# A change to a kernel

A Trainium2 kernel in Tile. Each change is traced through the code before it is run; then its result is given, and at the end why.

## The inputs

From the reference program:

~~~python
D_MODEL = 1024
BATCH = 1
SEQ = 1024
DEPTH = 2
D_INNER = 2 * D_MODEL
D_MLSTM = D_INNER // 2
D_RET = D_INNER - D_MLSTM
N_HEADS_MLSTM = 4
N_HEADS_RET = 4
HD_M = D_MLSTM // N_HEADS_MLSTM
HD_R = D_RET // N_HEADS_RET
CONV_K = 4
CHUNK = 64
EPS = 1e-6
ROPE_BASE = 10000.0
D_IN_PROJ = 5 * D_MLSTM + 2 * N_HEADS_MLSTM + 4 * D_RET
kernel_name = 'hybrid_mlstm_retention_parallel_heads'
_drawn_inputs = setup_inputs
def setup_inputs(seed: int = 0) -> dict:
    key = jax.random.key(seed)
    ks = jax.random.split(key, 16)
    f32 = jnp.float32
    x = jax.random.normal(ks[0], (BATCH, SEQ, D_MODEL), f32)
    c = jax.random.normal(ks[1], (BATCH, D_MODEL), f32)
    offset = jax.random.randint(ks[2], (BATCH, 1), 0, 4096, dtype=jnp.int32)
    positions = offset + jnp.arange(SEQ, dtype=jnp.int32)[None, :]
    w_ada = jax.random.normal(ks[3], (DEPTH, D_MODEL, 3 * D_MODEL), f32) * (0.5 * D_MODEL ** -0.5)
    b_ada = jax.random.normal(ks[4], (DEPTH, 3 * D_MODEL), f32) * 0.02
    norm_g = 1.0 + 0.02 * jax.random.normal(ks[5], (DEPTH, D_MODEL), f32)
    w_in = jax.random.normal(ks[6], (DEPTH, D_MODEL, D_IN_PROJ), f32) * (D_MODEL ** -0.5)
    conv_w = jax.random.normal(ks[7], (DEPTH, CONV_K, 2 * D_MLSTM), f32) * (CONV_K ** -0.5)
    conv_b = jax.random.normal(ks[8], (DEPTH, 2 * D_MLSTM), f32) * 0.02
    b_igate = jax.random.normal(ks[9], (DEPTH, N_HEADS_MLSTM), f32) * 0.1
    b_fgate = (jnp.linspace(3.0, 6.0, N_HEADS_MLSTM, dtype=f32)[None, :]
               + 0.1 * jax.random.normal(ks[10], (DEPTH, N_HEADS_MLSTM), f32))
    gn_m = 1.0 + 0.02 * jax.random.normal(ks[11], (DEPTH, D_MLSTM), f32)
    gn_r = 1.0 + 0.02 * jax.random.normal(ks[12], (DEPTH, D_RET), f32)
    w_out = jax.random.normal(ks[13], (DEPTH, D_INNER, D_MODEL), f32) * (D_INNER ** -0.5)
    final_g = 1.0 + 0.02 * jax.random.normal(ks[14], (D_MODEL,), f32)
    return {'x': x, 'c': c, 'positions': positions, 'w_ada': w_ada, 'b_ada': b_ada,
            'norm_g': norm_g, 'w_in': w_in, 'conv_w': conv_w, 'conv_b': conv_b,
            'b_igate': b_igate, 'b_fgate': b_fgate, 'gn_m': gn_m, 'gn_r': gn_r,
            'w_out': w_out, 'final_g': final_g}
def setup_inputs(seed=0):
    import zlib
    import numpy as np
    out = dict(_drawn_inputs(seed))
    spreads = {}
    factors = {'norm_g': 6.316,
     'conv_b': 64.0,
     'b_igate': 200.0,
     'gn_m': 22.254,
     'gn_r': 8.0,
     'final_g': 24.489}
    for name, (base, spread) in spreads.items():
        noise = np.random.default_rng([zlib.crc32(name.encode()), seed]).standard_normal(out[name].shape)
        drawn = base * np.exp(spread * noise) if base else spread * noise
        out[name] = __import__('jax').numpy.asarray(drawn.astype(out[name].dtype))
    for name, factor in factors.items():
        out[name] = (out[name] * factor).astype(out[name].dtype)
    return out
~~~

## The kernel

This version passes the check below. Parts that the changes do not touch are left out, as marked.

~~~python
import math
from contextlib import ExitStack
import numpy as np
import concourse.bass as bass
import concourse.tile as tile
from concourse import mybir
from concourse.masks import make_identity
from concourse._compat import with_exitstack
F32 = mybir.dt.float32
F32R = mybir.dt.float32r
I32 = mybir.dt.int32
AF = mybir.ActivationFunctionType
# ... lines 13 to 15 left out
P = 128
D = 1024
T = 1024
DEPTH = 2
HD = 256
NH = 4
KT = D // P
HALF = 512
CH = 256
NCH = T // CH
EPS = 1e-6
OFF_MQ, OFF_MK, OFF_MV, OFF_MO, OFF_MZ, OFF_I = 0, 1024, 2048, 3072, 4096, 5120
OFF_RQ, OFF_RK, OFF_RV, OFF_RZ = 5128, 6152, 7176, 8200
MAG_Q = 1.5 * 2.0 ** 17
MAG_I = 1.5 * 2.0 ** 23
BIG = 1e30
GAMMA = [1.0 - 2.0 ** (-5.0 - h) for h in range(NH)]
# ... lines 33 to 42 left out
        for tt in range(2):
# ... lines 44 to 55 left out
def tile_hybrid_trunk(ctx, tc, x, c, positions, w_ada, b_ada, norm_g, w_in, conv_w, conv_b,
                      b_igate, b_fgate, gn_m, gn_r, w_out, final_g, consts, out):
    nc = tc.nc
    V, A, G, PE, Q = nc.vector, nc.scalar, nc.gpsimd, nc.tensor, nc.sync
    x = x[0]
    out = out[0]
    cst = ctx.enter_context(tc.tile_pool(name="cst", bufs=1))
    big = ctx.enter_context(tc.tile_pool(name="big", bufs=60))
    wrk = ctx.enter_context(tc.tile_pool(name="wrk", bufs=2))
    dpool = ctx.enter_context(tc.tile_pool(name="dram", bufs=1, space=DRAM))
    pp = ctx.enter_context(tc.tile_pool(name="pp", bufs=2, space=PSUM))
    pa = ctx.enter_context(tc.tile_pool(name="pa", bufs=4, space=PSUM))
    uid = [0]
# ... lines 69 to 71 left out
    def bt(dt=F32, n=512):
        return big.tile([P, n], dt, tag="b", name=nm("b"))
    def wt(tag, n, bufs, dt=F32):
        return wrk.tile([P, n], dt, tag=tag, bufs=bufs, name=nm(tag))
    def ps_a():
        return pa.tile([P, 512], F32, tag="a", name=nm("pa"))
    def ps_p():
# ... lines 79 to 84 stand in the diff
        PE.matmul(o, lt[1], rt[0], start=False, stop=stop)
    ident = cst.tile([P, P], F32, tag="ident", name="ident")
    make_identity(nc, ident)
    ones = cst.tile([P, P], F32, tag="ones", name="ones")
    V.memset(ones, 1.0)
    mhalf = cst.tile([P, 4], F32, tag="mhalf", name="mhalf")
# ... lines 91 to 98 left out
    ydr = [[[dpool.tile([2, P, HALF], F32, name=f"ydr{l}_{h}_{i}") for i in range(2)] for h in range(8)]
           for l in range(DEPTH)]
    mdr = [dpool.tile([NH, T], F32, name=f"mdr{l}") for l in range(DEPTH)]
    cols, gsh = [], []
# ... lines 103 to 110 left out
        pt = ps_a()
# ... lines 112 to 120 left out
    for l in range(DEPTH):
        cols.append(load_cols(l))
        gsh.append(cst.tile([P, 2, KT], F32, tag=f"gsh{l}", name=f"gsh{l}"))
# ... lines 124 to 127 left out
    pt = ps_a()
    PE.transpose(pt[:, 0:8], crow[0:8, :], ident[0:8, 0:8])
    cact = cst.tile([P, KT], F32, tag="cact", name="cact")
# ... lines 131 to 133 left out
    V.tensor_scalar(cact, cact, 0.5, None, ALU.mult)
    def finish_gsh(l, k, psh, psc):
        cl = cols[l][0]
        V.tensor_tensor(gsh[l][:, 1, k:k + 1], psh, cl[:, 104 + k:105 + k], ALU.add)
# ... lines 138 to 155 stand in the diff
        for k in range(KT):
            raw = wt("raw", 512, 3)
            Q.dma_start(raw, w_ada[l, k * P:(k + 1) * P, c0:c0 + 512])
            if k == 0:
                V.tensor_scalar(acc, raw, cact[:, 0:1], None, ALU.mult)
# ... lines 161 to 209 stand in the diff
        for p in range(KT // kk):
            raw = wt("raw", 512, 3)
            Q.dma_start(raw.rearrange("p (a b) -> p a b", a=kk),
                        src[p * kk * P:(p + 1) * kk * P, c0:c0 + n].rearrange("(a p) b -> p a b", p=P))
            wH, wL = wt("wH", 512, 5, F32R), wt("wL", 512, 5, F32R)
            A.copy(wH, raw)
            G.tensor_tensor(wL, raw, f(wH), ALU.subtract)
# ... lines 217 to 229 stand in the diff
        for i in range(2):
            pi = wt("acc", 512, 4, I32)
            Q.dma_start(pi, positions[0:1, i * HALF:(i + 1) * HALF].to_broadcast([P, HALF]))
            ang = wt("th", 512, 4)
# ... lines 234 to 237 left out
            a2 = ang
# ... lines 239 to 250 left out
            for which, sh in ((1, 0.0), (0, 0.25)):
                tmp = bt()
                if sh:
                    V.tensor_scalar(turn, turn, sh, None, ALU.add)
                V.tensor_scalar(rnd, turn, MAG_I, -MAG_I, ALU.add, ALU.add)
                V.tensor_tensor(tmp, turn, rnd, ALU.subtract)
# ... lines 257 to 263 stand in the diff
        r3 = raw.rearrange("p (k g) -> p k g", k=KT)
        gH, gL = wt("wgH", KT * 36, 1, F32R), wt("wgL", KT * 36, 1, F32R)
        V.memset(f(gH), 0.0)
        V.memset(f(gL), 0.0)
        gH3 = gH.rearrange("p (k g) -> p k g", k=KT)
        gL3 = gL.rearrange("p (k g) -> p k g", k=KT)
# ... lines 270 to 307 stand in the diff
            V.tensor_tensor_scan(mx[0:4], on4[0:4], uh[0:4], prev.get("mx", 0.0), ALU.mult, ALU.max)
            Q.dma_start(mdr[l][:, half * HALF:(half + 1) * HALF], mx[0:4])
            V.tensor_copy(T4[64:68], mx[0:4])
# ... lines 311 to 316 stand in the diff
            V.tensor_copy(C4[:, half * 4:(half + 1) * 4],
                          pt.rearrange("p (t k h) -> p t k h", t=4, k=4)[:, :, :, 0:4])
        ME = wt("ME", 16, 1)
        M4 = ME.rearrange("p (h j) -> p h j", h=4)
# ... lines 321 to 323 left out
        eul4 = eul.rearrange("p (h t o) -> p h t o", h=4, o=2)
        V.memset(eul, 0.0)
        A.activation(eul4[:, :, :, 0], C4[:, :, 1, :].rearrange("p t h -> p h t"), AF.Exp)
        eH, eL = wt("eH", 64, 1, F32R), wt("eL", 64, 1, F32R)
# ... lines 328 to 330 left out
        em3 = em.rearrange("p (h t) -> p h t", h=4)
# ... lines 332 to 335 left out
        wi = wd[:, 0:24].rearrange("p (h j t) -> p h j t", h=4, j=3)
        we = wd[:, 24:48].rearrange("p (h j t) -> p h j t", h=4, j=3)
        dc = wd[:, 48:56].rearrange("p (h j) -> p h j", h=4)
        for h in range(NH):
            me = M4[:, h, 0:3].unsqueeze(2).to_broadcast([P, 3, 2])
            V.tensor_tensor(wi[:, h], me, C4[:, 2:8, 2, h].rearrange("p (j t) -> p j t", t=2), ALU.subtract)
# ... lines 342 to 372 stand in the diff
                j = half * 2 + jj
                for tt in range(2):
                    o = pt[:, jj * 512 + tt * HD:jj * 512 + (tt + 1) * HD]
# ... lines 376 to 381 stand in the diff
                for tt in range(2):
                    o = pt[:, jj * 512 + tt * HD:jj * 512 + (tt + 1) * HD]
                    if ml:
                        s = gt["eul4"][:, h, 2 * j + tt, 0:1]
                    else:
                        s = kc[:, C_GS + 2 * h + tt:C_GS + 2 * h + tt + 1]
                    A.activation(vH3[:, tt, 0:HD], o, AF.Copy, scale=s)
                    V.scalar_tensor_tensor(vL3[:, tt, 0:HD], o, s, f(vH3[:, tt, 0:HD]), ALU.mult, ALU.subtract)
                if ml:
                    for dst, src in ((vH3, gt["eH"]), (vL3, gt["eL"])):
# ... lines 392 to 398 stand in the diff
    def conv_silu(l, hg, which, m, pt):
        cl = cols[l][0]
        ct = which * 8 + hg * 2 + m
        for half in range(2):
            lo = half * HALF
            acc = wt("acc", 512, 4)
            A.activation(acc, pt[:, lo:lo + HALF], AF.Identity, bias=cl[:, 8 + ct:9 + ct],
                         scale=cl[:, 24 + 48 + ct:25 + 48 + ct])
            for d in range(1, 4):
                wcol = cl[:, 24 + 16 * (3 - d) + ct:25 + 16 * (3 - d) + ct]
                s = d if half == 0 else 0
                V.scalar_tensor_tensor(acc[:, s:], pt[:, lo + s - d:lo + HALF - d], wcol, acc[:, s:], ALU.mult, ALU.add)
            th = wt("th", 512, 4)
            A.activation(th, acc, AF.Tanh, scale=0.5)
# ... lines 413 to 418 stand in the diff
                continue
            if kt[j] is None:
                kH, kL = bt(F32R), bt(F32R)
                kt[j] = (kH.rearrange("p (a b) -> p a b", a=2), kL.rearrange("p (a b) -> p a b", a=2))
            pt = ps_a()
            for tt in range(2):
                PE.transpose(pt[:, tt * P:(tt + 1) * P], src[:, jj * CH + tt * P:jj * CH + (tt + 1) * P], ident)
            p3 = pt[:, 0:CH].rearrange("p (a b) -> p a b", a=2)
            dH, dL = kt[j][0][:, :, m * P:(m + 1) * P], kt[j][1][:, :, m * P:(m + 1) * P]
            if ml:
                kw = wt("mx", 516, 4)[:, 0:CH]
                k3 = kw.rearrange("p (a b) -> p a b", a=2)
                V.tensor_tensor(k3, p3, gt["we"][:, h, j, :].unsqueeze(2).to_broadcast([P, 2, P]), ALU.mult)
                split_to((dH, dL), k3)
            else:
# ... lines 434 to 454 stand in the diff
            s, u = wt("acc", 512, 4), wt("acc", 512, 4)
# ... lines 456 to 462 stand in the diff
            a, b = wt("th", 512, 4), wt("th", 512, 4)
            V.tensor_tensor(a, p1[:, sl], sinT[half], ALU.mult)
            V.tensor_tensor(b, p1[:, sl], cosT[half], ALU.mult)
            V.tensor_tensor(s, s, a, ALU.subtract)
            V.tensor_tensor(u, u, b, ALU.add)
            for m, src in ((0, s), (1, u)):
                t2 = (bt(F32R), bt(F32R))
# ... lines 470 to 483 stand in the diff
                Q.dma_start(mc, mdr[l][h:h + 1, j * CH:(j + 1) * CH].to_broadcast([P, CH]))
                dm = wt("mx", 516, 4)[:, 0:384]
                G.affine_select(dm[:, 0:256], mc, [[1, 256]], ALU.is_ge, BIG, base=0, channel_multiplier=-1)
                G.affine_select(dm[:, 256:384], mc[:, 128:256], [[1, 128]], ALU.is_ge, BIG, base=0, channel_multiplier=-1)
                for tt, sl in ((0, slice(0, 256)), (1, slice(256, 384))):
                    A.activation(dm[:, sl], dm[:, sl], AF.Exp, scale=-1.0, bias=gt["C4"][:, 2 * j + tt, 0, h:h + 1])
                dmat = dm
# ... lines 491 to 514 stand in the diff
                if j > 0:
                    pi = ps_a()
                    for dt in range(2):
                        qq = qT[dt][half]
                        mm3(pi[:, 0:W], (qq[0][:, ts], qq[1][:, ts]), (state[0][:, dt, 0:W], state[1][:, dt, 0:W]),
# ... lines 520 to 547 stand in the diff
                    else:
                        A.copy(nd3[:, tt, 0:W], po[:, 0:W])
# ... lines 550 to 557 stand in the diff
            for tt in range(2):
                V.bn_stats(st6[:, 6 * tt:6 * tt + 6], src[tt])
                V.bn_aggr(mv3[:, tt, :], st6[:, 6 * tt:6 * tt + 6])
            va = wt("va", 2, 2)
            rs = wt("rsd", 2, 2)
            if ml:
# ... lines 564 to 566 left out
                V.tensor_tensor(q, q, gt["em3"][:, h, 2 * j:2 * j + 2], ALU.max)
# ... lines 568 to 571 left out
                G.tensor_tensor(rs, va, mhalf[:, 0:2], ALU.pow)
                V.tensor_tensor(rs, rs, q, ALU.mult)
            else:
                V.tensor_tensor(va, mv3[:, :, 1], kc[:, C_EPS + 2 * h:C_EPS + 2 * h + 2], ALU.add)
# ... lines 576 to 585 stand in the diff
                    PE.transpose(py[:, ct * CH + tt * P:ct * CH + (tt + 1) * P], n3[:, tt, ct * P:(ct + 1) * P], ident)
            y = wt("th", 512, 4)
            for ct in range(2):
                V.scalar_tensor_tensor(y[:, ct * CH:(ct + 1) * CH], py[:, ct * CH:(ct + 1) * CH], gn_col(l, hg, ct),
# ... lines 590 to 596 stand in the diff
        else:
            banks = [ps_a() for _ in range(4)]
        for k in range(16):
            raw = wt("raw", 512, 3)
            Q.dma_start(raw, w_out[l, k * P:(k + 1) * P, cc * 512:(cc + 1) * 512])
            wH, wL = wt("wH", 512, 5, F32R), wt("wL", 512, 5, F32R)
            split_to((wH, wL), raw)
            if yT[half][k] is None:
                yr = wt("acc", 512, 4)
                Q.dma_start(yr, ydr[l][k // 2][half][k % 2])
                y2 = (bt(F32R), bt(F32R))
                split_to(y2, yr)
                yT[half][k] = y2
            yH, yL = yT[half][k]
# ... lines 611 to 616 stand in the diff
            srcx = x[row * P:(row + 1) * P] if l == 0 else xdr[row]
            Q.dma_start(xr, srcx[:, cc * 512:(cc + 1) * 512])
            tmp = wt("th", 512, 4)
            V.tensor_tensor(tmp, banks[tt], gb[cc], ALU.mult)
            V.tensor_tensor(xr, xr, tmp, ALU.add)
            if l < DEPTH - 1:
                Q.dma_start(xdr[row][:, cc * 512:(cc + 1) * 512], xr)
            A.activation(tmp, xr, AF.Square, accum_out=ss[tt][:, cc:cc + 1])
            xnew[tt][cc] = xr
    def row_rstd(ss, tag):
        s = cst.tile([P, 4], F32, tag=tag, bufs=2, name=nm("s"))
        for tt in range(4):
            V.tensor_tensor(s[:, tt:tt + 1], ss[tt][:, 0:1], ss[tt][:, 1:2], ALU.add)
        rs = cst.tile([P, 4], F32, tag=tag + "r", bufs=2, name=nm("rs"))
# ... lines 631 to 637 stand in the diff
        for tt in range(4):
            row = half * 4 + tt
            for cc in range(2):
                xr = bt()
                Q.dma_start(xr, x[row * P:(row + 1) * P, cc * 512:(cc + 1) * 512])
# ... lines 643 to 660 stand in the diff
                    for i in range(2):
# ... lines 662 to 680 stand in the diff
            fg = []
            for cc in range(2):
                t = bt()
                Q.dma_start(t, final_g[cc * 512:(cc + 1) * 512].unsqueeze(0).to_broadcast([P, 512]))
                fg.append(t)
        for half in range(2):
# ... lines 687 to 702 stand in the diff
_OUTS = [((1, T, D), 'float32')]
def kernel(**inputs):
    import numpy as _np
    import concourse.bacc as _bacc
# ... lines 707 to 709 left out
    for name in _INS:
        a = _np.ascontiguousarray(inputs[name])
        arrays[f"in_{name}_dram"] = a
        args.append(nc.dram_tensor(f"in_{name}_dram", a.shape, mybir.dt.from_np(a.dtype), kind="ExternalInput").ap())
    a = shape_constants()
    arrays["in_consts_dram"] = a
    args.append(nc.dram_tensor("in_consts_dram", a.shape, mybir.dt.from_np(a.dtype), kind="ExternalInput").ap())
    for i, (shape, dtype) in enumerate(_OUTS):
        dt = mybir.dt.from_np(_np.dtype(dtype))
        args.append(nc.dram_tensor(f"out_{i}_dram", shape, dt, kind="ExternalOutput").ap())
# ... lines 720 to 724 left out
~~~

## The check

Each version is built for the chip and then run in the instruction-level simulator with its race detector on. The run must end, and the outputs must be finite and agree with the reference within bounds. A version can fail by a data race, a semaphore race, a deadlock, NaN or inf, wrong values, a read of memory that it has not written, or a refusal by the build. The simulator fills memory that was never written with NaN and refuses most reads of bytes that still belong to an earlier tile. Tile gives a tile its slot at its first write; tiles of one tag take their slots in the order in which the code first writes them, while other ready work may be reordered; a deadlock over slots is found when the kernel is built.

## Change 1, to the kernel above

~~~diff
--- before.py
+++ after.py
@@ -79,6 +79,28 @@
         return pp.tile([P, 1024], F32, tag="p", name=nm("pp"))
     def f(ap):
         return ap.bitcast(F32)
+    clock = [0]
+    pending = []
+    def launch(gen, delay=0):
+        uid[0] += 1
+        pending.append([clock[0] + delay, uid[0], gen])
+    def tick():
+        clock[0] += 1
+        while True:
+            due = [p for p in pending if p[0] <= clock[0]]
+            if not due:
+                return
+            p = min(due, key=lambda q: (q[0], q[1]))
+            try:
+                p[0] = clock[0] + next(p[2])
+            except StopIteration:
+                pending.remove(p)
+    def drain():
+        while pending:
+            tick()
+    def run_units(gen):
+        for _ in gen:
+            tick()
     def mm3(o, lt, rt, start, stop):
         PE.matmul(o, lt[0], rt[0], start=start, stop=False)
         PE.matmul(o, lt[0], rt[1], start=False, stop=False)
@@ -138,18 +160,27 @@
         t1 = wt("sm1", 1, 2)
         V.scalar_tensor_tensor(t1, psc, 1.0, cl[:, 112 + k:113 + k], ALU.add, ALU.add)
         V.tensor_tensor(gsh[l][:, 0, k:k + 1], t1, cl[:, k:k + 1], ALU.mult)
-    def ada_columns_pe(l, k):
+    def ada_columns_first(l, k):
+        acc = wt("acc", 512, 4)
+        a2 = acc[:, 0:2 * P]
+        a3 = a2.rearrange("p (w b) -> p w b", w=2)
+        for part in range(4):
+            raw = bt()
+            r4 = raw.rearrange("p (a w b) -> p a w b", a=2, w=2)
+            for which in range(2):
+                Q.dma_start(r4[:, :, which, :], w_ada[l, part * 256:(part + 1) * 256,
+                                                      which * D + k * P:which * D + (k + 1) * P]
+                            .rearrange("(a p) b -> p a b", p=P))
+            for a in range(2):
+                kk = part * 2 + a
+                rr = raw[:, a * 256:(a + 1) * 256]
+                if kk == 0:
+                    V.tensor_scalar(a2, rr, cact[:, 0:1], None, ALU.mult)
+                else:
+                    V.scalar_tensor_tensor(a2, rr, cact[:, kk:kk + 1], a2, ALU.mult, ALU.add)
         pt = ps_a()
         for which in range(2):
-            for part in range(2):
-                raw = bt()
-                r3 = raw.rearrange("p (a b) -> p a b", a=4)
-                Q.dma_start(r3, w_ada[l, part * 512:(part + 1) * 512, which * D + k * P:which * D + (k + 1) * P]
-                            .rearrange("(a p) b -> p a b", p=P))
-                for a in range(4):
-                    kk = part * 4 + a
-                    PE.matmul(pt[:, which:which + 1], r3[:, a, :], cact[:, kk:kk + 1],
-                              start=kk == 0, stop=kk == 7)
+            PE.matmul(pt[:, which:which + 1], a2[:, which * P:(which + 1) * P], ones[:, 0:1], start=True, stop=True)
         finish_gsh(l, k, pt[:, 0:1], pt[:, 1:2])
     def ada_rows(l, c0):
         acc = wt("acc", 512, 4)
@@ -161,49 +192,46 @@
             else:
                 V.scalar_tensor_tensor(acc, raw, cact[:, k:k + 1], acc, ALU.mult, ALU.add)
         return acc
-    def ada_columns_dve(l):
-        for half in range(2):
+    def ada_columns_later(l):
+        for half in range(2):
+            accs = []
+            for which in range(2):
+                accs.append(ada_rows(l, which * D + half * 512))
+                yield 6
             pt = ps_a()
             for which in range(2):
-                acc = ada_rows(l, which * D + half * 512)
                 for i in range(4):
-                    PE.matmul(pt[:, which * 4 + i:which * 4 + i + 1], acc[:, i * P:(i + 1) * P], ones[:, 0:1],
+                    PE.matmul(pt[:, which * 4 + i:which * 4 + i + 1], accs[which][:, i * P:(i + 1) * P], ones[:, 0:1],
                               start=True, stop=True)
             for i in range(4):
                 finish_gsh(l, half * 4 + i, pt[:, i:i + 1], pt[:, 4 + i:5 + i])
-    def gate_rows(l):
-        res = []
+            yield 1
+    def gate_rows(l, res):
         for half in range(2):
             acc = ada_rows(l, 2 * D + half * 512)
             brow = wt("th", 512, 4)
             Q.dma_start(brow[0:1, :], b_ada[l, 2 * D + half * 512:2 * D + (half + 1) * 512].unsqueeze(0))
+            yield 5
             pt = ps_a()
             PE.matmul(pt, ones, acc, start=True, stop=False)
             PE.matmul(pt, ones[0:1, :], brow[0:1, :], start=False, stop=True)
             g = bt()
             V.tensor_copy(g, pt)
             res.append(g)
-        return res
-    def rstd_cols(ss, n):
-        ms = wt("ms", 4, 2)
-        V.tensor_scalar(ms[:, 0:n], ss, 1.0 / D, EPS, ALU.mult, ALU.add)
-        rs = wt("rs", 4, 2)
-        G.tensor_tensor(rs[:, 0:n], ms[:, 0:n], mhalf[:, 0:n], ALU.pow)
-        return rs
-    def norm_half(l, xt, sst, hT, half):
+    def norm_scale(xt, sst):
         for tt in range(4):
             for cc in range(2):
                 V.tensor_scalar(xt[tt][cc], xt[tt][cc], sst[tt], None, ALU.mult)
-        for k in range(KT):
-            pt = ps_a()
-            for tt in range(4):
-                PE.transpose(pt[:, tt * P:(tt + 1) * P], xt[tt][k // 4][:, (k % 4) * P:(k % 4 + 1) * P], ident)
-            hf = wt("acc", 512, 4)
-            V.tensor_scalar(hf, pt, gsh[l][:, 0, k:k + 1], gsh[l][:, 1, k:k + 1], ALU.mult, ALU.add)
-            hH, hL = bt(F32R), bt(F32R)
-            A.copy(hH, hf)
-            G.tensor_tensor(hL, hf, f(hH), ALU.subtract)
-            hT[k][half] = (hH, hL)
+    def norm_tile(l, xt, hT, half, k):
+        pt = ps_a()
+        for tt in range(4):
+            PE.transpose(pt[:, tt * P:(tt + 1) * P], xt[tt][k // 4][:, (k % 4) * P:(k % 4 + 1) * P], ident)
+        hf = wt("acc", 512, 4)
+        V.tensor_scalar(hf, pt, gsh[l][:, 0, k:k + 1], gsh[l][:, 1, k:k + 1], ALU.mult, ALU.add)
+        hH, hL = bt(F32R), bt(F32R)
+        A.copy(hH, hf)
+        G.tensor_tensor(hL, hf, f(hH), ALU.subtract)
+        hT[k][half] = (hH, hL)
     def load_w(src, c0, n):
         kk = 512 // n
         res = []
@@ -217,13 +245,14 @@
             for a in range(kk):
                 res.append((wH[:, a * n:(a + 1) * n], wL[:, a * n:(a + 1) * n]))
         return res
-    def proj_block(l, c0, hT):
-        w = load_w(w_in[l], c0, P)
-        pt = ps_p()
-        for half in range(2):
-            for k in range(KT):
-                mm3(pt[:, half * HALF:(half + 1) * HALF], w[k], hT[k][half], k == 0, k == KT - 1)
-        return pt
+    def half_block(pt, w, hT, half, k0, k1):
+        for k in range(k0, k1):
+            mm3(pt[:, half * HALF:(half + 1) * HALF], w[k], hT[k][half], k == 0, k == KT - 1)
+    def proj_units(pt, w, hT):
+        for half in range(2):
+            for k0 in (0, 4):
+                half_block(pt, w, hT, half, k0, k0 + 4)
+                yield
     rdr = [[dpool.tile([P, HALF], F32, name=f"rdr{i}{j}") for i in range(2)] for j in range(2)]
     def rotary_tables():
         c1, c2, c3 = two_pi_split()
@@ -257,7 +286,7 @@
                 V.tensor_scalar(tmp, tmp, 0.49999994, -0.49999994, ALU.min, ALU.max)
                 A.activation(tmp, tmp, AF.Sin, scale=2.0 * math.pi)
                 Q.dma_start(rdr[which][i], tmp)
-    def gates(l, hT):
+    def gate_weights(l):
         raw = wt("wgr", KT * 8, 1)
         Q.dma_start(raw.rearrange("p (k g) -> p k g", k=KT),
                     w_in[l, :, OFF_I:OFF_I + 8].rearrange("(k p) g -> p k g", p=P))
@@ -270,38 +299,43 @@
         for s, d in ((4, 0), (0, 32)):
             V.tensor_copy(gH3[:, :, d:d + 4], r3[:, :, s:s + 4])
             V.tensor_tensor(gL3[:, :, d:d + 4], r3[:, :, s:s + 4], f(gH3[:, :, d:d + 4]), ALU.subtract)
+        return gH3, gL3
+    def gate_chain(l, pgs, gt):
         bg = cols[l][1]
         COL = wt("COL", 8 * 16, 1)
         C4 = COL.rearrange("p (t k h) -> p t k h", t=8, k=4)
         prev = {}
-        on4 = None
-        for half in range(2):
-            pg = ps_a()
-            for k in range(KT):
-                mm3(pg[0:36, :], (gH3[:, k, :], gL3[:, k, :]), hT[k][half], k == 0, k == KT - 1)
+        fbs, lis_, es = [], [], []
+        for half in range(2):
+            pg = pgs[half]
             fb, li, e = bt(), bt(), bt()
             A.activation(fb[0:4], pg[0:4, :], AF.Identity, bias=bg[0:4, :])
             A.activation(li[32:36], pg[32:36, :], AF.Identity, bias=bg[32:36, :])
             A.activation(e[0:4], fb[0:4], AF.Abs)
             A.activation(e[0:4], e[0:4], AF.Exp, scale=-1.0)
-            A.activation(e[0:4], e[0:4], AF.Ln, bias=ones[0:4, 0:1])
+            fbs.append(fb)
+            lis_.append(li)
+            es.append(e)
+        for half in range(2):
+            A.activation(es[half][0:4], es[half][0:4], AF.Ln, bias=ones[0:4, 0:1])
+        on4 = bt()
+        V.memset(on4[0:4], 1.0)
+        T4s = []
+        for half in range(2):
+            fb, li, e = fbs[half], lis_[half], es[half]
             lf, lfq = fb, bt()
             V.scalar_tensor_tensor(lf[0:4], fb[0:4], 0.0, e[0:4], ALU.min, ALU.subtract)
             V.tensor_scalar(lfq[0:4], lf[0:4], MAG_Q, -MAG_Q, ALU.add, ALU.add)
             V.tensor_tensor(lf[0:4], lf[0:4], lfq[0:4], ALU.subtract)
-            if on4 is None:
-                on4 = bt()
-                V.memset(on4[0:4], 1.0)
             bq, br = bt(), bt()
             V.tensor_tensor_scan(bq[0:4], on4[0:4], lfq[0:4], prev.get("bq", 0.0), ALU.mult, ALU.add)
             V.tensor_tensor_scan(br[0:4], on4[0:4], lf[0:4], prev.get("br", 0.0), ALU.mult, ALU.add)
             liq, lir = bt(), bt()
             V.tensor_scalar(liq[0:4], li[32:36], MAG_Q, -MAG_Q, ALU.add, ALU.add)
-            lis = bt()
-            V.tensor_copy(lis[0:4], li[32:36])
-            V.tensor_tensor(lir[0:4], lis[0:4], liq[0:4], ALU.subtract)
+            V.tensor_copy(lir[0:4], li[32:36])
+            V.tensor_tensor(lir[0:4], lir[0:4], liq[0:4], ALU.subtract)
             T4, uh, mx = bt(), bt(), bt()
-            V.memset(T4, 0.0)
+            G.memset(T4, 0.0)
             V.tensor_tensor(uh[0:4], liq[0:4], bq[0:4], ALU.subtract)
             V.tensor_copy(T4[0:4], uh[0:4])
             V.tensor_tensor(T4[32:36], lir[0:4], br[0:4], ALU.subtract)
@@ -311,6 +345,10 @@
             V.tensor_tensor(uh[0:4], bq[0:4], mx[0:4], ALU.add)
             V.tensor_tensor(T4[96:100], uh[0:4], br[0:4], ALU.add)
             prev = {"bq": bq[0:4, 511:512], "br": br[0:4, 511:512], "mx": mx[0:4, 511:512]}
+            T4s.append(T4)
+        yield 7
+        for half in range(2):
+            T4 = T4s[half]
             pt = ps_a()
             for i in range(4):
                 PE.transpose(pt[:, i * P:(i + 1) * P], T4[:, i * P:(i + 1) * P], ident)
@@ -342,31 +380,39 @@
             V.tensor_tensor(we[:, h], C4[:, 0:6, 0, h].rearrange("p (j t) -> p j t", t=2), me, ALU.subtract)
         V.tensor_tensor(dc, M4[:, :, 0:2], M4[:, :, 1:3], ALU.subtract)
         A.activation(wd[:, 0:56], wd[:, 0:56], AF.Exp)
-        return dict(C4=C4, eul4=eul4, eH=eH, eL=eL, em3=em3, wi=wi, we=we, dc=dc)
-    def gate_path(l, hg, hT, ml):
-        res = [[None, None], [None, None]]
-        for m in range(2):
-            off = (hg % 4) * HD + m * P
-            pz = proj_block(l, (OFF_MZ if ml else OFF_RZ) + off, hT)
-            for half in range(2):
-                sl = slice(half * HALF, (half + 1) * HALF)
-                th = wt("th", 512, 4)
-                A.activation(th, pz[:, sl], AF.Tanh, scale=0.5)
-                g = wt("g", 512, 5)
-                V.scalar_tensor_tensor(g, th, 1.0, pz[:, sl], ALU.add, ALU.mult)
-                res[m][half] = g
-            if ml:
-                po = proj_block(l, OFF_MO + off, hT)
-                for half in range(2):
-                    sl = slice(half * HALF, (half + 1) * HALF)
-                    th = wt("th", 512, 4)
-                    A.activation(th, po[:, sl], AF.Tanh, scale=0.5)
-                    V.scalar_tensor_tensor(res[m][half], th, 1.0, res[m][half], ALU.add, ALU.mult)
-        return res
-    def v_path(l, hg, hT, ml, gt):
-        h = hg % 4
+        gt.update(C4=C4, eul4=eul4, eH=eH, eL=eL, em3=em3, wi=wi, we=we, dc=dc)
+    def z_evac(pz, res, m):
+        for half in range(2):
+            sl = slice(half * HALF, (half + 1) * HALF)
+            th = wt("th", 512, 4)
+            A.activation(th, pz[:, sl], AF.Tanh, scale=0.5)
+            g = wt("g", 512, 5)
+            V.scalar_tensor_tensor(g, th, 1.0, pz[:, sl], ALU.add, ALU.mult)
+            res[m][half] = g
+    def o_evac(po, res, m):
+        for half in range(2):
+            sl = slice(half * HALF, (half + 1) * HALF)
+            th = wt("th", 512, 4)
+            A.activation(th, po[:, sl], AF.Tanh, scale=0.5)
+            V.scalar_tensor_tensor(res[m][half], th, 1.0, res[m][half], ALU.add, ALU.mult)
+    def zcol(hg, m):
+        return (OFF_MZ if hg < 4 else OFF_RZ) + (hg % 4) * HD + m * P
+    def ocol(hg, m):
+        return OFF_MO + hg * HD + m * P
+    def gate_path(l, hg, hT, res, m0=0):
+        for m in range(m0, 2):
+            w = load_w(w_in[l], zcol(hg, m), P)
+            pz = ps_p()
+            yield from proj_units(pz, w, hT)
+            z_evac(pz, res, m)
+            if hg < 4:
+                w = load_w(w_in[l], ocol(hg, m), P)
+                po = ps_p()
+                yield from proj_units(po, w, hT)
+                o_evac(po, res, m)
+    def v_path(l, hg, hT, gt, vs):
+        h, ml = hg % 4, hg < 4
         w = load_w(w_in[l], (OFF_MV if ml else OFF_RV) + h * HD, HD)
-        vs = []
         for half in range(2):
             pt = ps_p()
             for jj in range(2):
@@ -376,6 +422,8 @@
                     ts = slice(jj * CH + tt * P, jj * CH + (tt + 1) * P)
                     for k in range(KT):
                         mm3(o, (hT[k][half][0][:, ts], hT[k][half][1][:, ts]), w[k], k == 0, k == KT - 1)
+                    if tt == 0:
+                        yield
                 vH, vL = bt(F32R, 516), bt(F32R, 516)
                 vH3 = vH.rearrange("p (a b) -> p a b", a=2)
                 vL3 = vL.rearrange("p (a b) -> p a b", a=2)
@@ -392,7 +440,7 @@
                         V.tensor_copy(dst[:, :, HD:HD + 2],
                                       f(src.rearrange("p (h t o) -> p h t o", h=4, o=2)[:, h, 2 * j:2 * j + 2, :]))
                 vs.append((vH3, vL3))
-        return vs
+                yield
     def split_to(dst, src):
         A.copy(dst[0], src)
         G.tensor_tensor(dst[1], src, f(dst[0]), ALU.subtract)
@@ -413,6 +461,8 @@
             V.scalar_tensor_tensor(acc, th, 1.0, acc, ALU.add, ALU.mult)
             yield half, acc
     def k_transposes(src, m, half, kt, h, ml, gt):
+        if False:
+            yield 0
         for jj in range(2):
             j = half * 2 + jj
             if j == NCH - 1:
@@ -434,21 +484,22 @@
                 gw = float(np.float32(GAMMA[h] ** CH))
                 A.activation(dH, p3, AF.Copy, scale=gw)
                 V.scalar_tensor_tensor(dL, p3, gw, f(dH), ALU.mult, ALU.subtract)
-    def qk_ml(l, hg, which, hT, gt, kt):
-        res = [[None, None], [None, None]]
+    def qk_ml(l, hg, which, hT, gt, kt, res):
         for m in range(2):
-            pt = proj_block(l, (OFF_MK if which else OFF_MQ) + hg * HD + m * P, hT)
+            w = load_w(w_in[l], (OFF_MK if which else OFF_MQ) + hg * HD + m * P, P)
+            pt = ps_p()
+            yield from proj_units(pt, w, hT)
             for half, acc in conv_silu(l, hg, which, m, pt):
                 t2 = (bt(F32R), bt(F32R))
                 split_to(t2, acc)
                 res[m][half] = t2
                 if which:
-                    k_transposes(acc, m, half, kt, hg, True, gt)
-        return res
-    def qk_ret(l, h, which, hT, kt, cosT, sinT):
+                    launch(k_transposes(acc, m, half, kt, hg, True, gt), 2 + half)
+    def qk_ret(l, h, which, hT, kt, res, cosT, sinT):
         base = (OFF_RK if which else OFF_RQ) + h * HD
-        res = [[None, None], [None, None]]
-        p0 = proj_block(l, base, hT)
+        w = load_w(w_in[l], base, P)
+        p0 = ps_p()
+        yield from proj_units(p0, w, hT)
         su = []
         for half in range(2):
             sl = slice(half * HALF, (half + 1) * HALF)
@@ -456,7 +507,9 @@
             V.tensor_tensor(s, p0[:, sl], cosT[half], ALU.mult)
             V.tensor_tensor(u, p0[:, sl], sinT[half], ALU.mult)
             su.append((s, u))
-        p1 = proj_block(l, base + P, hT)
+        w = load_w(w_in[l], base + P, P)
+        p1 = ps_p()
+        yield from proj_units(p1, w, hT)
         for half in range(2):
             sl = slice(half * HALF, (half + 1) * HALF)
             s, u = su[half]
@@ -470,14 +523,14 @@
                 split_to(t2, src)
                 res[m][half] = t2
                 if which:
-                    k_transposes(src, m, half, kt, h, False, None)
-        return res
-    def attention(l, hg, ml, gt, qT, kT, kt, vs, gp):
-        h = hg % 4
+                    launch(k_transposes(src, m, half, kt, h, False, None), 2 + half)
+    def attention(l, hg, gt, qT, kT, kt, vs, gp):
+        h, ml = hg % 4, hg < 4
         W = HD + 2 if ml else HD
-        state = None
-        cf = None
-        for j in range(NCH):
+        sds = [None] * NCH
+        nrm = [None] * NCH
+        st = {"state": None, "cf": None}
+        def scores(j):
             half, jo = j // 2, (j % 2) * CH
             if ml:
                 mc = wt("mx", 516, 4)[:, 0:CH]
@@ -491,24 +544,42 @@
             else:
                 dmat = rmask
             ps = ps_a()
-            for st, sl, t0 in ((0, slice(0, 256), 0), (1, slice(256, 384), P)):
+            for si, sl, t0 in ((0, slice(0, 256), 0), (1, slice(256, 384), P)):
                 for dt in range(2):
                     kk, qq = kT[dt][half], qT[dt][half]
-                    ks = slice(jo + st * P, jo + (st + 1) * P)
+                    ks = slice(jo + si * P, jo + (si + 1) * P)
                     qs = slice(jo + t0, jo + CH)
                     mm3(ps[:, sl], (kk[0][:, ks], kk[1][:, ks]), (qq[0][:, qs], qq[1][:, qs]), dt == 0, dt == 1)
             sd = wt("th", 512, 4)[:, 0:384]
             V.tensor_tensor(sd, ps[:, 0:384], dmat, ALU.mult)
             sH, sL = wt("sH", 384, 2, F32R), wt("sL", 384, 2, F32R)
             split_to((sH, sL), sd)
-            if j < NCH - 1:
+            sds[j] = (sH, sL)
+        def update(j):
+            if j == 0:
+                st["cf"] = wt("cf", 516, 1).rearrange("p (a b) -> p a b", a=2)
+            cf = st["cf"]
+            cH, cL = wt("cH", 516, 1, F32R), wt("cL", 516, 1, F32R)
+            new = (cH.rearrange("p (a b) -> p a b", a=2), cL.rearrange("p (a b) -> p a b", a=2))
+            for dt in range(2):
+                pu = ps_a()
+                for tt in range(2):
+                    kk = kt[j]
+                    mm3(pu[:, 0:W], (kk[0][:, tt, dt * P:(dt + 1) * P], kk[1][:, tt, dt * P:(dt + 1) * P]),
+                        (vs[j][0][:, tt, 0:W], vs[j][1][:, tt, 0:W]), tt == 0, tt == 1)
                 if j == 0:
-                    cf = wt("cf", 516, 1).rearrange("p (a b) -> p a b", a=2)
-                cH, cL = wt("cH", 516, 1, F32R), wt("cL", 516, 1, F32R)
-                new = (cH.rearrange("p (a b) -> p a b", a=2), cL.rearrange("p (a b) -> p a b", a=2))
-            nd = wt("mx", 516, 4) if ml else None
-            nd3 = nd.rearrange("p (a b) -> p a b", a=2) if ml else None
-            pin = []
+                    A.copy(cf[:, dt, 0:W], pu[:, 0:W])
+                else:
+                    dec = gt["dc"][:, h, j - 1:j] if ml else float(np.float32(GAMMA[h] ** CH))
+                    V.scalar_tensor_tensor(cf[:, dt, 0:W], cf[:, dt, 0:W], dec, pu[:, 0:W], ALU.mult, ALU.add)
+            split_to((new[0][:, :, 0:W], new[1][:, :, 0:W]), cf[:, :, 0:W])
+            st["state"] = new
+        def values(j):
+            half, jo = j // 2, (j % 2) * CH
+            state = st["state"]
+            sH, sL = sds[j]
+            nd3 = wt("mx", 516, 4).rearrange("p (a b) -> p a b", a=2) if ml else None
+            src = []
             for tt in range(2):
                 ts = slice(jo + tt * P, jo + (tt + 1) * P)
                 pi = None
@@ -520,28 +591,12 @@
                             dt == 0, ml and dt == 1)
                     if ml:
                         A.activation(nd3[:, tt, 0:W], pi[:, 0:W], AF.Copy, scale=gt["wi"][:, h, j - 1, tt:tt + 1])
-                pin.append(pi)
-            if j < NCH - 1:
-                for dt in range(2):
-                    pu = ps_a()
-                    for tt in range(2):
-                        kk = kt[j]
-                        mm3(pu[:, 0:W], (kk[0][:, tt, dt * P:(dt + 1) * P], kk[1][:, tt, dt * P:(dt + 1) * P]),
-                            (vs[j][0][:, tt, 0:W], vs[j][1][:, tt, 0:W]), tt == 0, tt == 1)
-                    if j == 0:
-                        A.copy(cf[:, dt, 0:W], pu[:, 0:W])
-                    else:
-                        dec = gt["dc"][:, h, j - 1:j] if ml else float(np.float32(GAMMA[h] ** CH))
-                        V.scalar_tensor_tensor(cf[:, dt, 0:W], cf[:, dt, 0:W], dec, pu[:, 0:W], ALU.mult, ALU.add)
-                split_to((new[0][:, :, 0:W], new[1][:, :, 0:W]), cf[:, :, 0:W])
-            src = []
-            for tt in range(2):
                 acc = not ml and j > 0
-                po = pin[tt] if acc else ps_a()
-                for st in range(tt + 1):
-                    so = (tt * P if st == 0 else 256)
+                po = pi if acc else ps_a()
+                for si in range(tt + 1):
+                    so = (tt * P if si == 0 else 256)
                     mm3(po[:, 0:W], (sH[:, so:so + P], sL[:, so:so + P]),
-                        (vs[j][0][:, st, 0:W], vs[j][1][:, st, 0:W]), st == 0 and not acc, st == tt)
+                        (vs[j][0][:, si, 0:W], vs[j][1][:, si, 0:W]), si == 0 and not acc, si == tt)
                 if ml:
                     if j > 0:
                         V.tensor_tensor(nd3[:, tt, 0:W], po[:, 0:W], nd3[:, tt, 0:W], ALU.add)
@@ -550,8 +605,6 @@
                     src.append(nd3[:, tt, 0:HD])
                 else:
                     src.append(po[:, 0:HD])
-            if j < NCH - 1:
-                state = new
             st6 = wt("st6", 12, 2)
             mv = wt("mv", 4, 2)
             mv3 = mv.rearrange("p (a b) -> p a b", a=2)
@@ -576,10 +629,13 @@
                 G.tensor_tensor(rs, va, mhalf[:, 0:2], ALU.pow)
             nmu = wt("nmu", 2, 2)
             V.scalar_tensor_tensor(nmu, mv3[:, :, 0], -1.0, rs, ALU.mult, ALU.mult)
-            n = wt("n", 512, 1)
-            n3 = n.rearrange("p (a b) -> p a b", a=2)
+            n3 = wt("n", 512, 1).rearrange("p (a b) -> p a b", a=2)
             for tt in range(2):
                 A.activation(n3[:, tt, :], src[tt], AF.Identity, scale=rs[:, tt:tt + 1], bias=nmu[:, tt:tt + 1])
+            nrm[j] = n3
+        def finish(j):
+            half, jo = j // 2, (j % 2) * CH
+            n3 = nrm[j]
             py = ps_a()
             for ct in range(2):
                 for tt in range(2):
@@ -590,7 +646,23 @@
                                        gp[ct][half][:, jo:jo + CH], ALU.mult, ALU.mult)
             Q.dma_start(ydr[l][hg][half][:, :, jo:jo + CH].rearrange("c p t -> p c t"),
                         y.rearrange("p (c t) -> p c t", c=2))
-    def out_group(l, half, cc, yT, gb, xnew, ss):
+        scores(0)
+        yield 1
+        scores(1)
+        yield 1
+        for j in range(NCH):
+            values(j)
+            yield 1
+            if j < NCH - 1:
+                update(j)
+                yield 1
+            else:
+                yield 1
+            if j + 2 < NCH:
+                scores(j + 2)
+            finish(j)
+            yield 1
+    def out_units(l, half, cc, yT, gb, xnew, ss):
         if cc == 0:
             t2 = [ps_p(), ps_p()]
             banks = [t2[i // 2][:, (i % 2) * 512:(i % 2 + 1) * 512] for i in range(4)]
@@ -611,6 +683,7 @@
             for tt in range(4):
                 ts = slice(tt * P, (tt + 1) * P)
                 mm3(banks[tt], (yH[:, ts], yL[:, ts]), (wH, wL), k == 0, k == 15)
+            yield
         for tt in range(4):
             row = half * 4 + tt
             xr = bt()
@@ -631,7 +704,23 @@
         V.tensor_scalar(s, s, 1.0 / D, EPS, ALU.mult, ALU.add)
         G.tensor_tensor(rs, s, mhalf, ALU.pow)
         return [rs[:, tt:tt + 1] for tt in range(4)]
+    def norm_later(l, xt, ss, hT, half):
+        sst = row_rstd(ss, "nrm")
+        norm_scale(xt, sst)
+        yield 4
+        for k in range(KT):
+            norm_tile(l, xt, hT, half, k)
+            yield 1
+    def final_rows(xn, ss, half, fg):
+        sst = row_rstd(ss, "nrm")
+        for tt in range(4):
+            row = half * 4 + tt
+            for cc in range(2):
+                V.scalar_tensor_tensor(xn[tt][cc], xn[tt][cc], sst[tt], fg[cc], ALU.mult, ALU.mult)
+                Q.dma_start(out[row * P:(row + 1) * P, cc * 512:(cc + 1) * 512], xn[tt][cc])
+    manual = ctx.enter_context(tc.manual_schedule(engines={mybir.EngineType.PE}))
     hT = [[None, None] for _ in range(KT)]
+    xts = []
     for half in range(2):
         xt = [[None, None] for _ in range(4)]
         ss = [cst.tile([P, 2], F32, tag="ss", bufs=8, name=nm("ss")) for _ in range(4)]
@@ -643,18 +732,42 @@
                 tmp = wt("th", 512, 4)
                 A.activation(tmp, xr, AF.Square, accum_out=ss[tt][:, cc:cc + 1])
                 xt[tt][cc] = xr
-        sst = row_rstd(ss, "nrm")
-        if half == 0:
+        norm_scale(xt, row_rstd(ss, "nrm"))
+        xts.append(xt)
+    for l in range(DEPTH):
+        gt = {}
+        gp = [[None, None], [None, None]]
+        gw = gate_weights(l)
+        wz, wo = load_w(w_in[l], zcol(0, 0), P), load_w(w_in[l], ocol(0, 0), P)
+        pgs = [ps_a(), ps_a()]
+        pz, po = ps_p(), ps_p()
+        def first(half, k):
+            mm3(pgs[half][0:36, :], (gw[0][:, k, :], gw[1][:, k, :]), hT[k][half], k == 0, k == KT - 1)
+            half_block(pz, wz, hT, half, k, k + 1)
+            half_block(po, wo, hT, half, k, k + 1)
+        if l == 0:
             for k in range(KT):
-                ada_columns_pe(0, k)
-        norm_half(0, xt, sst, hT, half)
-    for l in range(DEPTH):
-        gt = gates(l, hT)
+                ada_columns_first(0, k)
+                for half in range(2):
+                    norm_tile(0, xts[half], hT, half, k)
+                for half in range(2):
+                    first(half, k)
+                tick()
+        else:
+            for half in range(2):
+                for k in range(KT):
+                    first(half, k)
+                    tick()
+                if half == 0:
+                    drain()
+        launch(gate_chain(l, pgs, gt))
+        z_evac(pz, gp, 0)
+        o_evac(po, gp, 0)
         if l == 0:
             rotary_tables()
+        gb = []
         for hg in range(8):
             ml = hg < 4
-            h = hg % 4
             if hg == 4:
                 rot = [[], []]
                 for which in range(2):
@@ -662,19 +775,23 @@
                         t = wt("mx", 516, 4)[:, 0:HALF]
                         Q.dma_start(t, rdr[which][i])
                         rot[which].append(t)
-            gp = gate_path(l, hg, hT, ml)
-            vs = v_path(l, hg, hT, ml, gt)
+            if hg > 0:
+                gp = [[None, None], [None, None]]
+            run_units(gate_path(l, hg, hT, gp, 1 if hg == 0 else 0))
+            vs = []
+            run_units(v_path(l, hg, hT, gt, vs))
             kt = [None] * NCH
-            if ml:
-                kT = qk_ml(l, h, 1, hT, gt, kt)
-                qT = qk_ml(l, h, 0, hT, gt, None)
-            else:
-                kT = qk_ret(l, h, 1, hT, kt, *rot)
-                qT = qk_ret(l, h, 0, hT, None, *rot)
-            attention(l, hg, ml, gt, qT, kT, kt, vs, gp)
-            if hg == 4 and l + 1 < DEPTH:
-                ada_columns_dve(l + 1)
-        gb = gate_rows(l)
+            kT = [[None, None], [None, None]]
+            qT = [[None, None], [None, None]]
+            for which, res in ((1, kT), (0, qT)):
+                if ml:
+                    run_units(qk_ml(l, hg, which, hT, gt, kt, res))
+                else:
+                    run_units(qk_ret(l, hg % 4, which, hT, kt, res, *rot))
+            launch(attention(l, hg, gt, qT, kT, kt, vs, gp))
+            if hg == 1 and l + 1 < DEPTH:
+                launch(ada_columns_later(l + 1))
+        launch(gate_rows(l, gb))
         yT = [[None] * 16, [None] * 16]
         nhT = [[None, None] for _ in range(KT)]
         if l == DEPTH - 1:
@@ -687,16 +804,11 @@
             xn = [[None, None] for _ in range(4)]
             ss = [cst.tile([P, 2], F32, tag="ss", bufs=8, name=nm("ss")) for _ in range(4)]
             for cc in range(2):
-                out_group(l, half, cc, yT, gb, xn, ss)
-            sst = row_rstd(ss, "nrm")
+                run_units(out_units(l, half, cc, yT, gb, xn, ss))
             if l < DEPTH - 1:
-                norm_half(l + 1, xn, sst, nhT, half)
+                launch(norm_later(l + 1, xn, ss, nhT, half))
             else:
-                for tt in range(4):
-                    row = half * 4 + tt
-                    for cc in range(2):
-                        V.scalar_tensor_tensor(xn[tt][cc], xn[tt][cc], sst[tt], fg[cc], ALU.mult, ALU.mult)
-                        Q.dma_start(out[row * P:(row + 1) * P, cc * 512:(cc + 1) * 512], xn[tt][cc])
+                final_rows(xn, ss, half, fg)
         hT = nhT
 _INS = ['x', 'c', 'positions', 'w_ada', 'b_ada', 'norm_g', 'w_in', 'conv_w', 'conv_b', 'b_igate', 'b_fgate',
         'gn_m', 'gn_r', 'w_out', 'final_g']
~~~

### Trace

1. The hunks in order.
 - Helpers: `clock`, `pending`, `launch`, `tick`, `drain`, `run_units`.
 - `ada_columns_first`: tags "acc", "b", one "a" bank; a DVE sum, then a matmul against `ones`.
 - `ada_columns_later`, `gate_rows`: generators that hold "acc" (and `brow`, tag "th") over yields. `norm_half` splits into `norm_scale` and `norm_tile`.
 - `half_block`, `proj_units`: a projection in four units on one "p" tile.
 - `gate_weights`, `gate_chain`: `gt` is filled late; `T4` is cleared on GpSimd; `lis` is gone.
 - `z_evac`, `o_evac`, `gate_path`, `v_path`: tags "th", "g" (5), "p" (2), "b" (60).
 - `qk_ml`, `qk_ret`, `k_transposes`: transposes launched 2 or 3 ticks later.
 - `attention`: a generator of `scores`, `update`, `values`, `finish`; tags "mx" (4), "th", "sH"/"sL" (2), "cH"/"cL" (1), "n" (1), "a" (4).
 - `out_units`, `norm_later`, `final_rows`; `manual_schedule` for PE; a new main loop with `launch(attention(...))`.

2. The clock. `launch` stores `clock[0] + delay`, so a generator with delay 0 starts at the next tick. Attention then runs `scores(0)` at tick 1, `scores(1)` at 2, `values(j)` at 3+3j, `update(j)` at 4+3j and `finish(j)` at 5+3j, which puts `finish(3)` at 14. An mLSTM head gives 16+8+16 = 40 ticks and a retention head 8+8+16 = 32. Each attention therefore ends inside the next head.

3. Is `gt` filled before `gt["eul4"]` is read? `gate_chain` runs at tick 1 and, after `yield 7`, at tick 8. `gate_path` of hg 0 with `m0=1` makes 4+4 = 8 ticks, and `v_path` follows. `gt.update(...)` has run by then, and the `gt` readers in attention come later still.

4. PSUM, first phase. `pgs` hold two "a" banks and `pz`, `po` both "p" tiles. `ada_columns_first` and `norm_tile` pass through the other two "a" banks. The interleaved groups in `first` lie in different banks, so no `start` clears another group's bits, which per the Trainium skill's PSUM page happens per bank and quadrant. The single-matmul column groups in `ada_columns_first` accumulate nothing. This closes.

5. `out_units` with cc=1 takes all four "a" banks for 16 units. Is anything pending then that wants one? At half 0, cc=0 gives 16 ticks: `attention(7)` stops at 15 and `gate_rows` runs at 1, 6 and 11. At half 1, `norm_later` runs at 1 and then 5 to 12, stopping at 13. Nothing is left when cc=1 begins. `gb[0]` exists at tick 6, before its read after tick 16. `ydr[l][7]` of half 0 is read at k=14, after `finish(1)` at tick 8. For layer 1, `if half == 0: drain()` completes `hT[k][1]` before its use.

6. Tag "g", 5 slots. The old head holds 4. `z_evac` after tick 4 takes the fifth, and its second `g` waits for `finish(1)` at tick 8. Its `pz` stays in one "p" tile while units 5 to 8 use the other. For a retention head the last `g` waits for `finish(3)` at tick 14. Meanwhile `v_path` units 9 to 16 need only one "p" tile at a time. `finish(3)` is ahead on PE of anything that needs the held tile. No cycle.

7. Tag "b", 60 slots. hT 32, vs 8, kT 8, qT 8 and kt 6 make 62. Does the last q pair block? PE reaches `values(0)` at tick 3 and `update(0)` at tick 4 without q of half 1, and frees `vs[0]` and `kt[0]`. `scores(2)`, the first reader of half 1, comes at tick 5. The passing code had the same 62, with attention work likewise able to run before that last pair. At the end of layer 0 the count is yT 32 + nhT 16 + gb 2 + xn 8 = 58. This closes.

8. Tag "acc", 4 slots. `qk_ret` holds four (`s`, `u` for two halves). `attention` takes no "acc", and `ada_columns_later` runs at ticks 1, 7, 13, 14, 20 and 26 of hg 2, before any `qk_ret` and before the first `conv_silu` at tick 28. Step 2's rule confirms these figures: `yield 6` twice, then `yield 1`. The delayed transposes read their sources by tick 3, and new `s`, `u` come after tick 4. "sH" (2): `scores(j + 2)` follows `values(j)`. "n" (1): `finish(j)` precedes `values(j+1)`. "cH" (1): `update(j)` follows `values(j)`. All close.

9. Tag "mx", 4 slots. At hg 4 the code runs `t = wt("mx", 516, 4)[:, 0:HALF]` and `Q.dma_start(t, rdr[which][i])` for which 0, 1 and i 0, 1. That makes four tiles, kept in `rot` and read by `qk_ret(..., *rot)` for hg 4, 5, 6 and 7. In the old loop `attention` of hg 3 was complete in code before these loads. Now `launch(attention(l, hg, gt, ...))` at the end of hg 3 only queues it, and no tick comes before the `if hg == 4` block. Where does its first "mx" write fall?

10. It falls at tick 1 of `run_units(gate_path(...))` of hg 4, after the four rot loads. There `scores(0)`, with `ml` true, writes `mc = wt("mx", 516, 4)[:, 0:CH]`. First writes of one tag keep code order, so rot takes the slots first: four tiles, four slots. `mc` is the fifth. It needs one rot tile released, and each is released only after its last reader, in `qk_ret` of hg 7.

11. Could those readers run first? `V.tensor_tensor(s, p0[:, sl], cosT[half], ALU.mult)` needs `p0`, filled by PE. PE is under `tc.manual_schedule(engines={mybir.EngineType.PE})`, so its order is the code's. At tick 3 `values(0)` issues `mm3(po[:, 0:W], (sH[...], sL[...]), ...)`. sH comes from `sd`, `sd` from `dmat`, `dmat` from `dm`, and `dm` from `mc`. That matmul stands on PE before every `qk_ret` projection, the first of which is unit 17 of hg 4. The loop is: mc waits for rot's release, rot's release for the qk_ret reads, those for p0, p0 for the `values(0)` matmul, and that for mc.

12. Does the cycle rest on the PE order alone? Without it, `finish` of hg 3 must still read `gp` before more than one of the "g" tiles of later heads can exist, and attention 3 must release its "b" tiles before hg 4 to 7 can be stored. The rot tiles cannot finish their readers at hg 7 either way. Earlier heads have no such hold: `mc`, `dm`, `kw` and `nd3` are short-lived.

13. Remaining places. `V.tensor_tensor(lir[0:4], lir[0:4], liq[0:4], ...)` is in place on the same partitions. `G.memset(T4, 0.0)` targets SBUF, legal for GpSimd. `pending.remove(p)` finds its entry, since the uid is unique. No new tag or larger tile appears, so space does not grow. The inner lines of `manual_schedule` are not printed; in-order PE is its plain reading.

14. Weighing. The "mx" cycle at hg 4 of layer 0 depends on no timing: four live rot tiles come ahead of the fifth tile that attention 3 needs. It is a wait over slots, found when the kernel is built, so no numeric result is reached. No other fault was found. The forecast is a deadlock.

Verdict before the run: it deadlocks (chance of passing: 4 in 100).

### Result

The version deadlocked.

~~~text
DeadlockException: Deadlock detected!
Tile mx_1136_5975 (needed by I-5976, InstDMACopy from kernel.py::537) is waiting for a slot of tag 'mx' of pool 'wrk' (bufs=4); all of that tag's slots are held by mx_1125_5942, mx_1126_5944, mx_1127_5946, mx_1128_5948.
Tile wH_1217_6369 (needed by I-6371, InstTensorCopy from kernel.py::243) is waiting for a slot of tag 'wH' of pool 'wrk' (bufs=5); all of that tag's slots are held by wH_1133_5958, wH_1168_6138, wH_1171_6144, wH_1211_6357, wH_1214_6363.
Tile raw_1267_6745 (needed by I-6746, InstDMACopy from kernel.py::240) is waiting for a slot of tag 'raw' of pool 'wrk' (bufs=3); all of that tag's slots are held by raw_1216_6367, raw_1219_6373, raw_1264_6739.
If the tiles on a line above must be live at the same time, raise bufs= for their tag or give some of them another tag.
  line 832, in kernel: with tile.TileContext(nc) as tc:
~~~

## Trying a fix

Steps 9 to 11 found this: mx_1136 is the `mc` of hg 3's `scores(0)`, and mx_1125, 1126, 1127 and 1128 are the four `rot` tiles. The repair must load `rot` after that attention's last "mx" write, `values(3)` at tick 12.

~~~diff
--- before.py
+++ after.py
@@ -769,4 +769,9 @@
         for hg in range(8):
             ml = hg < 4
+            if hg > 0:
+                gp = [[None, None], [None, None]]
+            run_units(gate_path(l, hg, hT, gp, 1 if hg == 0 else 0))
+            vs = []
+            run_units(v_path(l, hg, hT, gt, vs))
             if hg == 4:
                 rot = [[], []]
@@ -776,9 +781,4 @@
                         Q.dma_start(t, rdr[which][i])
                         rot[which].append(t)
-            if hg > 0:
-                gp = [[None, None], [None, None]]
-            run_units(gate_path(l, hg, hT, gp, 1 if hg == 0 else 0))
-            vs = []
-            run_units(v_path(l, hg, hT, gt, vs))
             kt = [None] * NCH
             kT = [[None, None], [None, None]]
~~~

At hg 4, `gate_path` and `v_path` make 8+8 = 16 ticks, and attention of hg 3 stops by tick 15. All its "mx" tiles then precede `rot`, and `qk_ret` still follows the loads. Space does not change. The retention heads, the end of layer 0 and layer 1 have not yet been scheduled, so a second fault could show there; the "b", "g" and "p" counts for them appear to close. Chance of passing: 82 in 100.

The patched version passed the check.

The pass confirms that loading `rot` after `v_path` of hg 4 breaks the cycle and that the check meets no second fault; it was not run on a chip. The patch cures the fault. The four loads now take their slots behind attention 3's "mx" tiles, as they did in the passing code before the change. "The repair must load" is too strong: a separate tag for `rot` could, given space, also serve.

## Why change 1 failed

The deciding rule is that first writes of one tag keep code order, so a queued generator's tiles take their place where its tick runs, not where `launch` stands. It comes from the stated slot order and the code. Before the change `attention` of hg 3 was complete in code before the `rot` loads, so its short-lived tiles could not stand behind them.

On a chip. The build stops while the instructions are being ordered, so no program exists and nothing reaches a chip.

The trace in hindsight. The forecast was right, by the right cause, and steps 9 to 11 decided it. The tick counts of steps 2 and 8 hold on a recount with one exception: step 2 gives every mLSTM head 40 ticks, but hg 0 has 32, since `m0=1` leaves its `gate_path` the 8 that step 3 counts. Also, step 2's "Each attention therefore ends inside the next head" leaves out hg 7, whose attention ends in `out_units`, as step 5 counts. Step 13 took the PE order from the name `manual_schedule`, whose rules are not printed; the stalled `wH` and `raw` tiles agree with it. The slot claims of steps 6 to 8 are supported by the patched version, which leaves those tags and ticks alone; step 12's variant without PE order was not run.

To carry over. When a call is turned into queued work, list the long-lived tiles first written between the queueing and its last tick, and count them against `bufs` with those of the queued work's own tiles of the same tag that must be live at the same time. Then check whether their last readers must wait for that work, through data, through a slot or through their place on an engine kept in code order.
